# A change to a kernel

A Trainium2 kernel in raw Bass. Each change is traced through the code before it is run; then its result is given, and at the end why.

## The inputs

From the reference program:

~~~python
D_MODEL = 1024
BATCH = 1
SEQ = 512
DEPTH = 2
D_CONV = D_MODEL
CONV_WIDTH = 3
RET_HEADS = 4
RET_QK_DIM = 128
RET_V_DIM = 256
RET_QK = RET_HEADS * RET_QK_DIM
RET_V = RET_HEADS * RET_V_DIM
CHUNK = 128
ROPE_BASE = 10000.0
D_FF = 4 * D_MODEL
EPS = 1e-6
MAX_START = 1024
IN_SIZES = (D_CONV, D_CONV, D_CONV, RET_QK, RET_QK, RET_V, RET_V, D_MODEL, D_MODEL)
D_IN = 3 * D_CONV + 2 * RET_QK + 2 * RET_V + 2 * D_MODEL
DEPTH_2 = 1
GRID_W = 64
CTX_LEN = 256
N_MIXERS = 2
N_MOD = 6
NORM_EPS = 1e-6
NA_HEADS = 16
NA_HEAD_DIM = D_MODEL // NA_HEADS
NA_WIN_H = 8
NA_WIN_W = 16
HY_FILTER_WIDTH = 64
HY_EMB_DIM = 33
HY_BANDS = (HY_EMB_DIM - 1) // 2
HY_SHORT_WIDTH = 3
HY_DECAY_TARGET = 1e-2
HY_SHORT_DECAY_PCT = 0.3
HY_LONG_DECAY_PCT = 1.5
D_FF_2 = 2816
FFN_CONV_WIDTH = 3
_drawn_inputs = setup_inputs
def setup_inputs(seed=0):
    out = dict(first_inputs(seed))
    for name, value in second_inputs(seed + 1).items():
        if name != "x":
            out[name + "_2"] = value
    return out
def setup_inputs(seed=0):
    import zlib
    import numpy as np
    out = dict(_drawn_inputs(seed))
    spreads = {}
    factors = {'ret_norm': 6.576,
     'norm_final': 2.727,
     'l0_norm1_2': 7.842,
     'l0_na_q_gain_2': 8.0,
     'l0_na_k_gain_2': 8.0,
     'l0_na_rpb_2': 8.0,
     'l0_ffn_conv_b_2': 31.567,
     'l0_norm2_2': 8.0}
    for name, (base, spread) in spreads.items():
        noise = np.random.default_rng([zlib.crc32(name.encode()), seed]).standard_normal(out[name].shape)
        drawn = base * np.exp(spread * noise) if base else spread * noise
        out[name] = __import__('jax').numpy.asarray(drawn.astype(out[name].dtype))
    for name, factor in factors.items():
        out[name] = (out[name] * factor).astype(out[name].dtype)
    return out
~~~

## The kernel

This version passes the check below. Parts that the changes do not touch are left out, as marked.

~~~python
from contextlib import ExitStack
import numpy as np
import concourse.bass as bass
from concourse import mybir
F32 = mybir.dt.float32
F32R = mybir.dt.float32r
I32 = mybir.dt.int32
ACT = mybir.ActivationFunctionType
ALU = mybir.AluOpType
AX_X = mybir.AxisListType.X
P = 128
D = 1024
DT = D // P
S = 512
DEPTH = 2
EPS = 1e-6
RING = 4
BLK = DT * P
LOW_COLS = 2 * P
RH, RQK, RV = 4, 128, 256
TOK = S // P
ROPE_BASE = 10000.0
FF = 4 * D
FF_GROUPS = FF // D
V_WIDE = 512
V_TILES = D // V_WIDE
QK_JOBS = 2 * RH
V_JOBS = RH * RV // P
G_JOBS = RH * RV // P
PAIR_JOBS = 2 * DT
CONV_JOBS = 3 * DT
O_JOBS = DT
JOB_V = 0
JOB_QK = JOB_V + V_JOBS
JOB_G = JOB_QK + QK_JOBS
# ... lines 36 to 42 stand in the diff
LAYER_JOBS = JOB_FF + FF_GROUPS * FF_GROUP_JOBS
TILE_H = 0
TILE_V = TILE_H + DT
TILE_QK = TILE_V + V_JOBS
TILE_OG = TILE_QK + QK_JOBS
TILE_BZ = TILE_OG + DT
TILE_MIX = TILE_BZ + DT
TILE_H2 = TILE_MIX + DT
TILE_FF = TILE_H2 + DT
LAYER_TILES = TILE_FF + FF_GROUPS * DT
EV_G = 0
EV_RET = EV_G + G_JOBS
EV_MIX = EV_RET + DT
EV_LAYER = EV_MIX + DT
MOD_TILES = 6 * DT
MOD_LAYER = MOD_TILES // DEPTH
MOD_GROUP = MOD_LAYER // FF_GROUPS
MOD_CTX = 2 * DT // FF_GROUPS
MOD_REST = MOD_GROUP - MOD_CTX
MOD_ORDER = [t for g in range(FF_GROUPS) for t in
             [g * MOD_CTX + s for s in range(MOD_CTX)] + [2 * DT + g * MOD_REST + s for s in range(MOD_REST)]]
MOD_ORDER += range(2 * DT + FF_GROUPS * MOD_REST, MOD_TILES)
CTX = 256
GRID_W, GRID_H = 64, S // 64
NH, HD = 16, 64
WIN = 16
CT = CTX // P
TILES = NH // 2
STEPS = TOK
KEYS = 256
KEY0 = [0, 64, 192, 256]
KIND = [0, 1, 1, 2]
REAL = [slice(0, 192), slice(0, KEYS), slice(64, KEYS)]
REAL_KEYS = [s.stop - s.start for s in REAL]
MASKS = sum(REAL_KEYS)
MASK_OFF = [0, REAL_KEYS[0], REAL_KEYS[0] + REAL_KEYS[1]]
UNIT_KEYS = KEYS + CTX
HEAD_KEYS = S + CTX
BIAS_SLOTS = 3
BIAS_LEN = 3 * KEYS
REACH_COLS = 32
REACH = REACH_COLS * GRID_H
TOEPLITZ_OFF = [REACH - 192, 0, 0]
V_STARTS = [0, 64, 192, 320, 384]
VA, VB, VC, VD, VE, VX0, VX1 = range(7)
CHUNK_COLS = [[KEYS, KEYS + P, 64, 0], [KEYS, KEYS + P, 0, 128], [KEYS, KEYS + P, 128, 0], [KEYS, KEYS + P, 64, 128]]
SHARED_V = [VB, VD]
OWN_V = [[(VA, slice(0, 64)), (VC, slice(0, P))], [(VC, slice(0, P)), (VE, slice(64, P))]]
MASKED = 1e30
# ... lines 92 to 111 left out
PAR_N1 = PAR_FINAL + DT
PAR_N2 = PAR_N1 + DT
PAR_QG = PAR_N2 + DT
PAR_KG = PAR_QG + 1
PAR_CONV2 = PAR_KG + 1
PAR_CB2 = PAR_CONV2 + 3 * FF2_T
PAR_BMOD = PAR_CB2 + FF2_T
PAR_BCTX = PAR_BMOD + 2 * MOD_TILES
PAR_FREQ = PAR_BCTX + 4 * DT
PAR_COND = PAR_FREQ + 1
PARAMS = -(-(PAR_COND + 2 * DT) // 8) * 8
HALF_PI = float(np.pi / 2)
PI_LOW = 3.1415925
INV_2PI = float(1.0 / (2.0 * np.pi))
TWO_PI_1 = 6.28125
TWO_PI_2 = 1.9350051879882812e-03
TWO_PI_3 = float(2 * np.pi - 6.28125 - 1.9350051879882812e-03)
ROUND_MAGIC = 12582912.0
def build(nc, x, ctx_in, weights, mod_weights, params, positions, decay, key_mask, rpb, block_ones, ident, out):
    ROUNDS = weights.shape[0] // RING
    X_PARTS, X_PART = DT // 2, 2
    LATE = 2
    ctx = ExitStack()
    with ctx:
        sem = lambda name: ctx.enter_context(nc.semaphore(name))
        KB = 1024
        base = -(-nc.sbuf_base // 64) * 64
        def at(name, offset, shape, dt=F32):
            return nc.alloc_sbuf_tensor_at(name, [P, *shape], dt, offset=base + offset)
        def pair(name, offset):
            return (at(name + "_hi", offset, [DT, S], F32R), at(name + "_lo", offset + 16 * KB, [DT, S], F32R),
                    at(name + "_hi_f", offset, [DT, S]), at(name + "_lo_f", offset + 16 * KB, [DT, S]))
        X = at("X", 0, [DT, S])
        H_hi, H_lo, Hf, Hlf = pair("H", 16 * KB)
        A_hi, A_lo, Af, Alf = pair("A", 48 * KB)
        B_hi, B_lo, Bf, Blf = pair("B", 80 * KB)
        C_hi, C_lo, Cf, Clf = pair("C", 112 * KB)
        w_raw = at("w_raw", 144 * KB, [RING, BLK])
        w_hi = at("w_hi", 160 * KB, [RING, BLK], F32R)
        w_lo = at("w_lo", 176 * KB, [RING, BLK], F32R)
        decay_sb = at("decay_sb", 192 * KB, [RH, S])
        rope = at("rope", 200 * KB, [2, S])
        par = at("par", 204 * KB, [PARAMS])
        ones = at("ones", 204 * KB + 4 * PARAMS, [P])
        mod = at("mod", 204 * KB + 4 * PARAMS + 512, [2 * MOD_TILES])
        cond = at("cond", 204 * KB + 4 * PARAMS + 512 + 8 * MOD_TILES, [DT, 2])
        eps = at("eps", 204 * KB + 4 * PARAMS + 512 + 8 * MOD_TILES + 64, [1])
        small = at("small", 204 * KB + 4 * PARAMS + 512 + 8 * MOD_TILES + 96, [8])
        mod_ctx = at("mod_ctx", 204 * KB + 4 * PARAMS + 512 + 8 * MOD_TILES + 320, [4 * DT])
# ... lines 161 to 167 stand in the diff
        w5_hi = at("w5_hi", 48 * KB, [BLK], F32R)
        w5_lo = at("w5_lo", 52 * KB, [BLK], F32R)
        shift_parts = at("shift_parts", 220 * KB, [DT, 2], F32R)
        up_shift = at("up_shift", 220 * KB + 64, [2])
        turns = at("turns", 128 * KB, [2, S])
        E = at("E", 104 * KB, [4, S])
        ROOT, SUMSQ = 2, 3
        SQUARES = (2, 0)
        ctx_acc = at("ctx_acc", 106 * KB, [MOD_CTX, P])
        mod_w = at("mod_w", 80 * KB, [MOD_GROUP, BLK])
        ST = at("ST", 112 * KB, [3, 2, S], F32R)
        st_tmp = at("st_tmp", 124 * KB, [2, S])
        V_hi = at("V_hi", 80 * KB, [TOK, RH * RV], F32R)
        V_lo = at("V_lo", 96 * KB, [TOK, RH * RV], F32R)
        z_pos = at("z_pos", 124 * KB, [S], I32)
        z = at("z", 48 * KB, [2, S + 4])
        HC_hi = at("HC_hi", 48 * KB, [DT, CTX], F32R)
        HC_lo = at("HC_lo", 56 * KB, [DT, CTX], F32R)
        HC_lo_f = at("HC_lo_f", 56 * KB, [DT, CTX])
        ctx_sb = at("ctx_sb", 64 * KB, [DT, CTX])
        both_gains = at("both_gains", 211 * KB + 64, [2 * DT])
        weigh_roots = at("weigh_roots", 211 * KB + 128, [DT])
        eps_sq = at("eps_sq", 211 * KB + 192, [1])
        SUM1, SQUARES1 = 2, (0, 1)
        q_hi = at("q_hi", 96 * KB, [2, S], F32R)
        q_lo = at("q_lo", 100 * KB, [2, S], F32R)
        q_lo_f = at("q_lo_f", 100 * KB, [2, S])
        k_hi = at("k_hi", 104 * KB, [2 * HEAD_KEYS + S - CTX], F32R)
        k_lo = at("k_lo", 110 * KB, [2 * HEAD_KEYS + S - CTX], F32R)
        k_lo_f = at("k_lo_f", 110 * KB, [2 * HEAD_KEYS + S - CTX])
        v_sb = at("v_sb", 116 * KB, [2, 7, P])
        prob = at("prob", 123 * KB, [2, S])
        pt = at("pt", 127 * KB, [2, 4, 2, P])
        toeplitz = at("toeplitz", 135 * KB, [2, REACH])
        mask_sb = at("mask_sb", 137 * KB, [MASKS])
        block_sb = at("block_sb", 137 * KB + 4 * MASKS, [P])
        ident_sb = at("ident_sb", 221 * KB, [P])
        sq_q = at("sq_q", 137 * KB + 4 * (MASKS + 2 * P), [S])
        sq_kc = at("sq_kc", 139 * KB + 4 * (MASKS + 2 * P), [CTX])
        sq_k = at("sq_k", 78 * KB, [S])
        vt = at("vt", 94 * KB, [S])
        bias = at("bias", 192 * KB, [BIAS_SLOTS * BIAS_LEN + CTX])
        vt_ctx = at("vt_ctx", 203 * KB, [CTX])
        ctx_sq = at("ctx_sq", 72 * KB, [DT, CTX])
        ctx_sum = at("ctx_sum", 218 * KB, [CTX])
        ctx_root = at("ctx_root", 219 * KB, [CTX])
        gated = at("gated", 192 * KB, [2, S + 2])
        conv = at("conv", 197 * KB, [2, S])
        gains = at("gains", 204 * KB + 4 * PARAMS + 512 + 8 * MOD_TILES + 128, [3 * DT + 8])
        stat = at("stat", 204 * KB + 4 * PARAMS + 512 + 8 * MOD_TILES + 256, [12])
        MIN, SUM, INV, IDLE = 0, 2, 4, 6
        CTX_BANK, SUM_BANK, SCORE_BANKS, TURN_BANK, OUT_BANK = 2, 3, (4, 5), 6, 7
# ... lines 220 to 229 stand in the diff
        jobs_done = sem("jobs_done")
        bank_free = sem("bank_free")
        tiles_ready = sem("tiles_ready")
        ev_ready = sem("ev_ready")
        ss_ready = sem("ss_ready")
        ms_ready = sem("ms_ready")
        rt_ready = sem("rt_ready")
        h_scaled = sem("h_scaled")
        h_high = sem("h_high")
        sc_ready = sem("sc_ready")
        st_ready = sem("st_ready")
        pv_done = sem("pv_done")
        o_copied = sem("o_copied")
        var_ready = sem("var_ready")
        squares_added = sem("squares_added")
        dev_ready = sem("dev_ready")
        x_loaded = [sem(f"x_loaded{j}") for j in range(X_PARTS)]
        x_squared = sem("x_squared")
        sq_done = sem("sq_done")
        mod_read = sem("mod_read")
        both_ready = sem("both_ready")
        weights_ready = sem("weights_ready")
        sq1_done = sem("sq1_done")
        u_ready = sem("u_ready")
        ss1_ready = sem("ss1_ready")
        last_squared = sem("last_squared")
        wo_high = sem("wo_high")
        wo_squared = sem("wo_squared")
        wo_parts = sem("wo_parts")
        shift_split = sem("shift_split")
        shift_mm = sem("shift_mm")
        scaled_up = sem("scaled_up")
        ms1_ready = sem("ms1_ready")
        rt1_ready = sem("rt1_ready")
        ctx_loaded = sem("ctx_loaded")
        ctx_squared = sem("ctx_squared")
        par_loaded = sem("par_loaded")
        positions_loaded = sem("positions_loaded")
        first_low = sem("first_low")
        first_split = sem("first_split")
        decay_loaded = sem("decay_loaded")
        angles_ready = sem("angles_ready")
        sines_ready = sem("sines_ready")
        cond_sig = sem("cond_sig")
        mod_loaded = sem("mod_loaded")
        mod_summed = sem("mod_summed")
        mod_used = sem("mod_used")
        mod_reduced = sem("mod_reduced")
        ident_loaded = sem("ident_loaded")
# ... lines 279 to 327 left out
        def g_kept(m):
            return early[:, m, :] if m < EARLY_G else Cf[:, m, :]
# ... lines 330 to 337 left out
        def head_bias(head, kind):
            o = (head % BIAS_SLOTS) * BIAS_LEN + kind * KEYS
            own = bias[:, o:o + KEYS]
# ... lines 341 to 344 left out
        def _(sp):
# ... lines 346 to 374 left out
            for m in range(DT):
                sp.wait_ge(bank_free, ROUNDS * RING - DT + RING + m + 1)
# ... lines 377 to 379 left out
        def _(pool):
# ... lines 381 to 394 left out
            for L in range(DEPTH):
                core = L * LAYER_JOBS + JOB_G + EARLY_G + RING - 1
# ... lines 397 to 399 left out
                for h in range(RH):
                    pool.wait_ge(o_copied, L * RH + (h + 1))
                    nc.gpsimd.tensor_tensor(Alf[:, h, :], Alf[:, h, :], Alf[:, RH + h, :],
# ... lines 403 to 406 left out
            def head_biases(head):
# ... lines 408 to 413 left out
                for kind in range(3):
# ... lines 415 to 417 left out
                    last = nc.gpsimd.tensor_tensor(
                        bias[:, o:o + n], mask_sb[:, MASK_OFF[kind]:MASK_OFF[kind] + n],
# ... lines 420 to 438 left out
        def _(pe):
# ... lines 440 to 443 left out
            def job(n, q, hi, lo, tiles, kt=DT, bank=None):
                pe.wait_ge(w_lo_ready, n + 1)
                pe.wait_ge(bank_free, n + 1)
# ... lines 447 to 456 left out
            def norm_sum(v, by_token=False):
                pe.wait_ge(ss_ready, v + 1)
                if by_token:
                    if v:
                        pe.wait_ge(mod_reduced, v // 2 * FF_GROUPS)
                    for t in range(TOK):
                        nc.tensor.matmul(ps[:, TOKEN_BANK, 2 * t:2 * t + 2], E[:, SUMSQ, t * P:(t + 1) * P],
                                         ones[:, 0:2], start=True, stop=True)
                nc.tensor.matmul(ps[:, NORM_BANK, :], ones[:, :], E[:, SUMSQ, :], start=True,
                                 stop=True).then_inc(ms_ready, 1)
            def value_jobs(L, n0, tiles):
                pe.wait_ge(bank_free, n0 + RING)
                for i in range(V_JOBS // RING):
                    if i == 1:
                        pe.wait_ge(rt_ready, 2 * L + 1)
                        if L:
                            pe.wait_ge(mod_read, L)
                    for q in range(RING):
                        if i == 0 and q == (2 if L else 3):
                            norm_sum(2 * L, True)
                        halves = L == 0 and i == 0 and q < 2
                        if halves:
                            pe.wait_ge(first_low, q + 1)
                        else:
                            pe.wait_ge(w_lo_ready, n0 + i * RING + (q + 1))
                        for kk in range(V_TILES):
                            if halves and kk == 1:
                                pe.wait_ge(w_lo_ready, n0 + (q + 1))
                            k = q * V_TILES + kk
                            pe.wait_ge(tiles_ready, tiles + (k + 1))
                            for t in range(TOK):
                                mm = product(ps[:, i * TOK + t, :],
                                             (H_hi[:, k, t * P:(t + 1) * P], H_lo[:, k, t * P:(t + 1) * P]),
                                             [w[:, q, kk * V_WIDE:(kk + 1) * V_WIDE] for w in (w_hi, w_lo)],
                                             k == 0, k == DT - 1)
                        mm.then_inc(jobs_done, 1)
            def attention(L, n):
                def g_job(m):
                    job(n + JOB_G + m, m % RING, H_hi, H_lo, L * LAYER_TILES + TILE_H,
                        bank=EARLY_BANKS[m] if m < EARLY_G else None)
                def scores(u):
                    h, j = divmod(u, TOK)
                    if j == 0:
                        pe.wait_ge(tiles_ready, L * LAYER_TILES + TILE_QK + 2 * (h + 1))
                    if u >= 3:
                        pe.wait_ge(st_ready, L * 16 + (u - 2))
                    k_tile = slice(j * P, (j + 1) * P)
                    product(ps[:, RET_BANKS[u % 3], 0:S - j * P], (A_hi[:, RH + h, k_tile], A_lo[:, RH + h, k_tile]),
                            (A_hi[:, h, j * P:S], A_lo[:, h, j * P:S]), True, True).then_inc(sc_ready, 1)
# ... lines 506 to 511 stand in the diff
                        pe.wait_ge(o_copied, L * RH + (h - 1))
                    cols = S - j * P
                    for t in range(2):
                        v = slice((2 * h + t) * P, (2 * h + t + 1) * P)
                        mm = product(ps[:, O_BANKS[h % 2] + t, j * P:S], (V_hi[:, j, v], V_lo[:, j, v]),
                                     (ST[:, u % 3, 0, 0:cols], ST[:, u % 3, 1, 0:cols]), j == 0, j == TOK - 1)
                    mm.then_inc(pv_done, 1)
                def variance(h):
# ... lines 520 to 544 stand in the diff
            pe.sem_inc(mod_used, 1)
            for L in range(DEPTH):
                n = L * LAYER_JOBS
                tiles = L * LAYER_TILES
                value_jobs(L, n + JOB_V, tiles + TILE_H)
                jobs(n + JOB_QK, QK_JOBS, H_hi, H_lo, tiles + TILE_H)
                attention(L, n)
                jobs(n + JOB_CONV, CONV_JOBS, H_hi, H_lo, tiles + TILE_H)
                with pe.Fori(0, PAIR_JOBS // RING) as i:
                    for q in range(RING):
                        if q % 2 == 0:
                            job(n + JOB_RET + i * RING + q, q, H_hi, H_lo, tiles + TILE_H)
                        else:
                            job(n + JOB_RET + i * RING + q, q, C_hi, C_lo, tiles + TILE_OG)
                with pe.Fori(0, PAIR_JOBS // RING) as i:
                    for q in range(RING):
                        if q % 2 == 0:
                            job(n + JOB_MIX + i * RING + q, q, H_hi, H_lo, tiles + TILE_H)
                        else:
                            job(n + JOB_MIX + i * RING + q, q, B_hi, B_lo, tiles + TILE_BZ)
                jobs(n + JOB_O, O_JOBS, A_hi, A_lo, tiles + TILE_MIX)
                for g in range(FF_GROUPS):
                    hi, lo = ((A_hi, A_lo), (C_hi, C_lo))[g % 2]
                    ng = n + JOB_FF + g * FF_GROUP_JOBS
                    if g == 0:
                        job(ng, 0, H_hi, H_lo, tiles + TILE_H2)
                        norm_sum(2 * L + 1)
                        for m in range(1, DT):
                            job(ng + m, m % RING, H_hi, H_lo, tiles + TILE_H2)
                    elif L == DEPTH - 1 and g == FF_GROUPS - 1:
                        for m in range(DT):
                            job(ng + m, m % RING, H_hi, H_lo, tiles + TILE_H2)
                            if m == 3:
                                pe.wait_ge(ctx_ss_ready, 1)
                                nc.tensor.matmul(ps[:, NORM_BANK, 0:CTX], ones[:, :], ctx_sum[:, :], start=True,
                                                 stop=True).then_inc(ctx_ms_ready, 1)
                    else:
                        jobs(ng, DT, H_hi, H_lo, tiles + TILE_H2)
                    jobs(ng + DT, DT, hi, lo, tiles + TILE_FF + g * DT)
                    pe.wait_ge(mod_summed, L * FF_GROUPS + g + 1)
                    if L == 0 and g == 0:
                        pe.wait_ge(ident_loaded, 16)
                    pe.wait_ge(mod_reduced, L * FF_GROUPS + g)
                    summed = [mod_w[:, s, 0:P] for s in range(MOD_GROUP)]
                    if L == 0:
                        summed += [ctx_acc[:, s, :] for s in range(MOD_CTX)]
                    for s, src in enumerate(summed):
                        mm = nc.tensor.transpose(ps[:, MOD_BANK + s // TOK, s % TOK * P:(s % TOK + 1) * P], src,
                                                 ident_sb[:, :])
# ... lines 594 to 614 left out
            def dense_ctx(T, kind):
                n = job_of(T, kind)
                pe.wait_ge(w_lo_ready, n + 1)
                if kind == "k":
# ... lines 619 to 621 left out
                    if T == 0:
                        pe.wait_ge(bank_free, ATT_JOB - 1 + RING)
# ... lines 624 to 735 left out
            def pair_job(n, q0, ready, counted, hi, lo):
                pe.wait_ge(w_lo_ready, n + q0 + 2)
                pe.wait_ge(bank_free, n + q0 + 2)
# ... lines 739 to 745 left out
            def split_sum(v, last, count):
                pe.wait_ge(ss_ready, v + 1)
                nc.tensor.matmul(ps[:, NORM_BANK, :], ones[:, :], E[:, SUMSQ, :], start=True, stop=False)
                pe.wait_ge(last, count)
                nc.tensor.matmul(ps[:, NORM_BANK, :], ones[:, :], E[:, 0, :], start=False,
# ... lines 751 to 756 left out
            nc.tensor.matmul(ps[:, TOKEN_BANK, :], ones[:, :], early[:, SUM1, :], start=True,
# ... lines 758 to 851 left out
            pe.wait_ge(bank_free, WO_JOB + WO_AHEAD + 2)
# ... lines 853 to 874 left out
        def _(act):
# ... lines 876 to 897 left out
            def gate(r, s, src, dst):
                act.wait_ge(bank_free, r * RING + (s + 1 + RING))
# ... lines 900 to 905 left out
            def root(v, dst, by_token=False):
                act.wait_ge(ms_ready, v + 1)
                if by_token:
                    nc.scalar.activation(token_rstd[:, :], ps[:, TOKEN_BANK, 0:2 * TOK], ACT.Sqrt, bias=eps[:, :],
                                         scale=1.0 / D)
                nc.scalar.activation(dst, ps[:, NORM_BANK, :], ACT.Sqrt, bias=eps[:, :],
# ... lines 912 to 915 left out
            def final_parts(n, m):
                act.wait_ge(bank_free, n + m + RING + 1)
                nc.scalar.activation(E[:, SQUARES[m % 2] if m else SUMSQ, :], X[:, m, :], ACT.Square,
                                     scale=weigh_roots[:, m:m + 1]).then_inc(sq_done, 1)
                nc.scalar.activation(early[:, SQUARES1[m % 2] if m else SUM1, :], X[:, m, :], ACT.Square).then_inc(sq1_done, 1)
                nc.scalar.activation(in_columns(Hlf[:, m, :]), by_column(X[:, m, :]), ACT.Copy,
                                     scale=both_gains[:, m:m + 1]).then_inc(u_ready, 1)
            def stream_parts(n, m, base, L):
                act.wait_ge(bank_free, n + m + RING + 1)
# ... lines 925 to 934 left out
            def ctx_high(m):
                act.wait_ge(hc_scaled, m + 1)
                nc.scalar.activation(HC_hi[:, m, :], HC_lo_f[:, m, :], ACT.Identity,
                                     bias=vector(SH1, m, 1)).then_inc(hc_high, 1)
            def high_parts(v, shift, between=None):
                for m in range(DT):
                    act.wait_ge(h_scaled, v * DT + (m + 1))
                    nc.scalar.activation(H_hi[:, m, :], Hlf[:, m, :], ACT.Identity,
                                         bias=vector(shift, m)).then_inc(h_high, 1)
                    if between is not None and m == DT - 2:
                        ahead_at(between)
            def first_half(q, half):
                if half == 0:
                    act.wait_ge(w_loaded[q], 16)
                cols = slice(half * V_WIDE, (half + 1) * V_WIDE)
                nc.scalar.activation(w_hi[:, q, cols], w_raw[:, q, cols],
                                     ACT.Copy).then_inc(w_hi_ready if half else first_split, 1)
            act.wait_ge(par_loaded, 16)
            for j in range(X_PARTS):
                part = slice(j * X_PART, (j + 1) * X_PART)
                act.wait_ge(x_loaded[j], 16)
                for m in range(j * X_PART, (j + 1) * X_PART):
                    stream_high(m, PAR_NORM1, 0)
                    if j < 2:
                        first_half(j, m % X_PART)
                if j == 2:
                    first_high(j)
                if j:
                    part = slice((j - 1) * X_PART, j * X_PART)
                    nc.scalar.activation(Af[:, part, :], X[:, part, :], ACT.Square).then_inc(x_squared, 1)
            part = slice((X_PARTS - 1) * X_PART, DT)
            nc.scalar.activation(Af[:, part, :], X[:, part, :], ACT.Square).then_inc(x_squared, 1)
            nc.scalar.activation(cond[:, :, :], par[:, PAR_COND:PAR_COND + 2 * DT], ACT.Sigmoid).then_inc(cond_sig, 1)
            act.dma_start(decay_sb[:, :, :], decay).then_inc(decay_loaded, 16)
            act.dma_start(ident_sb[:, :], ident).then_inc(ident_loaded, 16)
            for L in range(DEPTH):
                r = L * (LAYER_JOBS // RING)
                norm_round(r + JOB_V // RING, 2 * L, True)
                if L == 0:
                    act.wait_ge(angles_ready, 1)
                    nc.scalar.activation(rope[:, 0, :], Cf[:, 4, :], ACT.Sin).then_inc(sines_ready, 1)
                    nc.scalar.activation(rope[:, 1, :], Cf[:, 5, :], ACT.Sin).then_inc(sines_ready, 1)
                phase(r + JOB_V // RING + 1, (V_JOBS + QK_JOBS) // RING - 1)
                def g_gate(m):
                    act.wait_ge(bank_free, L * LAYER_JOBS + JOB_G + m + 1 + RING)
                    kept = g_kept(m)
                    nc.scalar.activation(kept, kept, ACT.Silu).then_inc(ev_ready, 1)
                for m in range(EARLY_G):
                    ahead(r + JOB_G // RING, m)
                for m in range(EARLY_G):
                    g_gate(m)
                for h in range(RH):
                    act.wait_ge(pv_done, L * (RH * TOK) + TOK * (h + 1))
                    for t in range(2):
                        nc.scalar.activation(Clf[:, 2 * h + t, :], ps[:, O_BANKS[h % 2] + t, :], ACT.Copy)
# ... lines 990 to 996 stand in the diff
                    g_gate(m)
                phase(r + JOB_CONV // RING, CONV_JOBS // RING)
                phase(r + JOB_RET // RING, PAIR_JOBS // RING, gates(Af))
                phase(r + JOB_MIX // RING, PAIR_JOBS // RING, gates(Cf))
                for m in range(O_JOBS):
                    ahead(r + (JOB_O + m) // RING, m % RING)
                    stream_parts(L * LAYER_JOBS + JOB_O, m, PAR_NORM2, L)
                for g in range(FF_GROUPS):
                    rg = r + (JOB_FF + g * FF_GROUP_JOBS) // RING
                    act.wait_ge(mod_used, L * FF_GROUPS + g + 1)
                    act.dma_start(mod_w[:, :, :], mod_weights[L * FF_GROUPS + g]).then_inc(mod_loaded, 16)
                    if g == 0:
                        norm_round(rg, 2 * L + 1)
                        phase(rg + 1, DT // RING - 1)
                    elif L == DEPTH - 1 and g == FF_GROUPS - 1:
                        act.wait_ge(both_ready, 1)
                        nc.scalar.activation(weigh_roots[:, :], both_gains[:, DT:2 * DT], ACT.Sqrt).then_inc(weights_ready, 1)
                        act.wait_ge(jobs_done, ATT_JOB - FF_GROUP_JOBS + RING)
                        act.dma_start(ctx_sb[:, :, :], ctx_in).then_inc(ctx_loaded, 16)
                        for m in range(DT):
                            ahead(rg + m // RING, m % RING)
                            if m == 0:
                                act.wait_ge(ctx_loaded, 16)
                                nc.scalar.activation(ctx_sq[:, :, :], ctx_sb[:, :, :], ACT.Square).then_inc(ctx_squared, 1)
                            if m == 3:
                                act.wait_ge(ctx_ms_ready, 1)
                                nc.scalar.activation(ctx_root[:, :], ps[:, NORM_BANK, 0:CTX], ACT.Sqrt, bias=eps[:, :],
                                                     scale=1.0 / D).then_inc(ctx_rt_ready, 1)
                            if m >= 6:
                                ctx_high(m - 6)
                    else:
                        phase(rg, DT // RING)
                    if g < FF_GROUPS - 1:
                        phase(rg + DT // RING, DT // RING)
                    else:
                        for m in range(DT):
                            ahead(rg + (DT + m) // RING, m % RING)
                            if L < DEPTH - 1:
                                stream_parts(rg * RING + DT, m, PAR_NORM1, L + 1)
                            else:
                                if m < 6:
                                    ctx_high(2 + m)
                                final_parts(rg * RING + DT, m)
            act.wait_ge(jobs_done, ATT_JOB + RING)
            act.wait_ge(mod_used, DEPTH * FF_GROUPS + 1)
            act.dma_start(mask_sb[:, :], key_mask).then_inc(late_loaded, 16)
            act.dma_start(block_sb[:, :], block_ones).then_inc(late_loaded, 16)
            for side in range(2):
                act.dma_start(toeplitz[:, side, :], rpb[side]).then_inc(toep_loaded[side], 16)
# ... lines 1046 to 1062 left out
            def head_roots(T, kind):
                act.wait_ge(sum_ready[kind], T + 1)
                src = ctx_sums(T) if kind == "kc" else ps[:, SUM_BANK, :]
                nc.scalar.activation(squared[kind][:, :], src, ACT.Sqrt, bias=eps[:, :],
                                     scale=1.0 / HD).then_inc(root_ready[kind], 1)
            def exponential(g, head):
                act.wait_ge(min_ready, 2 * g + head + 1)
                nc.scalar.activation(prob[:, head, :], prob[:, head, :], ACT.Exp,
                                     bias=stat[:, MIN + head:MIN + head + 1], scale=-1.0,
# ... lines 1072 to 1084 left out
            nc.scalar.activation(in_columns(rstd_sq[:, :]), by_column(ps[:, NORM_BANK, :]), ACT.Sqrt, bias=eps_sq[:, :],
# ... lines 1086 to 1089 left out
            nc.scalar.activation(rstd[:, :], ps[:, TOKEN_BANK, :], ACT.Sqrt, bias=eps[:, :],
# ... lines 1091 to 1145 left out
            def wo_parts_high(m):
                act.wait_ge(bank_free, WO_JOB + m + RING + 1)
# ... lines 1148 to 1160 left out
            for g, kt in enumerate(FF2_GROUPS):
                def gate(r, i, s):
# ... lines 1163 to 1165 left out
                    if isinstance(r, int) and r == FF2_ROUND and t == 0:
                        act.wait_ge(scaled_up, 1)
                        nc.scalar.activation(gated[:, 0, 1:S + 1], E[:, 0, :], ACT.Identity,
                                             bias=up_shift[:, 0:1]).then_inc(ev_ready, 1)
# ... lines 1170 to 1174 left out
                    nc.scalar.activation(conv[:, t, :], conv[:, t, :], ACT.Gelu,
                                         bias=par[:, bass.ds(m + PAR_CB2, 1)]).then_inc(ev_ready, 1)
# ... lines 1177 to 1192 left out
        def _(dve):
# ... lines 1194 to 1219 left out
            def add_to_stream(r, i, q):
                job_done(r, q)
                m = i * RING + q
                V.tensor_tensor(X[:, m, :], X[:, m, :], ps[:, q, :], ALU.add).then_inc(bank_free, 1)
# ... lines 1224 to 1227 left out
            def finish_last(m):
# ... lines 1229 to 1234 left out
                if m:
                    last = V.tensor_tensor(early[:, SUM1, :], early[:, SUM1, :], early[:, SQUARES1[m % 2], :], ALU.add)
# ... lines 1237 to 1246 left out
            V.memset(ones[:, :], 1.0)
            V.memset(eps[:, :], EPS)
# ... lines 1249 to 1319 left out
            for L in range(DEPTH):
# ... lines 1321 to 1330 left out
                for i in range(V_JOBS // RING):
                    job_done(r + (JOB_V // RING + i), RING - 1)
                    for t in range(TOK):
# ... lines 1334 to 1340 left out
                                                   token_rstd[:, 2 * t:2 * t + 1], ALU.add, ALU.mult)
                        if i == 0:
                            last.then_inc(bank_free, 2)
                        cols = slice(i * 512, (i + 1) * 512)
                        split(Cf[:, 0, :], V_hi[:, t, cols], V_lo[:, t, cols])
                    if i == 0:
                        dve.wait_ge(sines_ready, 2)
                        for a in range(2):
                            V.tensor_tensor(turns[:, a, :], rope[:, a, :], rstd[:, :], ALU.mult)
                fence()
                dve.wait_ge(decay_loaded, 16)
                def gate_in(r, q, dst):
                    job_done(r, q)
                    V.tensor_tensor(dst, ps[:, q, :], rstd[:, :], ALU.mult).then_inc(bank_free, 1)
                for i in range(QK_JOBS // RING):
                    for q in range(RING):
                        job_done(r + JOB_QK // RING + i, q)
                        half = P // 2
                        V.tensor_tensor(Cf[:, 0, :], ps[:, q, :], turns[:, 0, :], ALU.mult)
                        V.tensor_tensor(Cf[half:P, 1, :], ps[0:half, q, :], turns[0:half, 1, :], ALU.mult)
                        V.tensor_tensor(Cf[0:half, 1, :], ps[half:P, q, :], turns[half:P, 1, :],
                                        ALU.mult).then_inc(bank_free, 1)
                        fence()
                        m = (q % 2) * RH + (i * RING + q) // 2
                        V.tensor_tensor(Alf[:, m, :], Cf[:, 0, :], Cf[:, 1, :], ALU.add)
                        split(Alf[:, m, :], A_hi[:, m, :], A_lo[:, m, :])
                def g_in(m):
                    job_done(r + (JOB_G + m) // RING, m % RING)
                    bank = EARLY_BANKS[m] if m < EARLY_G else m % RING
                    V.tensor_tensor(g_kept(m), ps[:, bank, :], rstd[:, :], ALU.mult).then_inc(bank_free, 1)
                def decayed(u):
                    h, j = divmod(u, TOK)
                    n = S - j * P
                    dve.wait_ge(sc_ready, L * (RH * TOK) + (u + 1))
                    if u >= 3:
                        dve.wait_ge(pv_done, L * (RH * TOK) + (u - 2))
                    V.tensor_tensor(st_tmp[:, u % 2, 0:n], ps[:, RET_BANKS[u % 3], 0:n], decay_sb[:, h, 0:n], ALU.mult)
                    split(st_tmp[:, u % 2, 0:n], ST[:, u % 3, 0, 0:n], ST[:, u % 3, 1, 0:n], st_ready)
                def head_inverse(h):
                    dve.wait_ge(dev_ready, L * RH + (h + 1))
                    V.reciprocal(root_of(h), root_of(h))
                    fence()
                def gated_head(m):
                    V.scalar_tensor_tensor(out=Bf[:, 6, :], in0=Clf[:, m, :], scalar=column(PAR_RET + m, L),
                                           in1=root_of(m // 2), op0=ALU.mult, op1=ALU.mult)
                    fence()
                    dve.wait_ge(ev_ready, L * EV_LAYER + (EV_G + m + 1))
                    V.tensor_tensor(Clf[:, m, :], g_kept(m), Bf[:, 6, :], ALU.mult)
                    if m == 0:
# ... lines 1390 to 1398 stand in the diff
                    if m % 2 == 0:
                        head_inverse(m // 2)
                    gated_head(m)
                    if m + EARLY_G < G_JOBS:
                        g_in(m + EARLY_G)
                V.memset(z[:, :, 0:2], 0.0)
                with dve.Fori(0, DT // RING) as i:
                    for t in range(RING):
                        s = 3 * t
                        rs = lambda s: r + JOB_CONV // RING + i * 3 + s // RING
                        m = i * RING + t
                        job_done(rs(s), s % RING)
                        V.tensor_tensor(Af[:, 3, :], ps[:, s % RING, :], rstd_sq[:, :], ALU.mult).then_inc(bank_free, 1)
                        fence()
                        job_done(rs(s + 1), (s + 1) % RING)
                        V.tensor_tensor(z[:, t % 2, 2:S + 2], Af[:, 3, :], ps[:, (s + 1) % RING, :],
                                        ALU.mult).then_inc(bank_free, 1)
                        fence()
                        V.tensor_scalar(Af[:, 4, :], z[:, t % 2, 2:S + 2], column(PAR_CONV + 2 * DT, L, m), None, ALU.mult)
                        fence()
                        V.scalar_tensor_tensor(out=Af[:, 5, :], in0=z[:, t % 2, 1:S + 1],
                                               scalar=column(PAR_CONV + DT, L, m), in1=Af[:, 4, :],
                                               op0=ALU.mult, op1=ALU.add)
                        fence()
                        V.scalar_tensor_tensor(out=Af[:, 4, :], in0=z[:, t % 2, 0:S],
                                               scalar=column(PAR_CONV, L, m), in1=Af[:, 5, :],
                                               op0=ALU.mult, op1=ALU.add)
                        fence()
                        V.tensor_tensor(Af[:, 4, :], Af[:, 4, :], rstd[:, :], ALU.mult)
                        fence()
                        job_done(rs(s + 2), (s + 2) % RING)
                        V.tensor_tensor(Blf[:, m, :], Af[:, 4, :], ps[:, (s + 2) % RING, :],
                                        ALU.mult).then_inc(bank_free, 1)
                        split(Blf[:, m, :], B_hi[:, m, :], B_lo[:, m, :])
                with dve.Fori(0, PAIR_JOBS // RING) as i:
                    for q in range(0, RING, 2):
                        gate_in(r + JOB_RET // RING + i, q, Af[:, q, :])
                        dve.wait_ge(ev_ready, L * EV_LAYER + i * 2 + (EV_RET + q // 2 + 1))
                        job_done(r + JOB_RET // RING + i, q + 1)
                        V.tensor_tensor(Alf[:, i * 2 + q // 2, :], Af[:, q, :], ps[:, q + 1, :],
                                        ALU.mult).then_inc(bank_free, 1)
                with dve.Fori(0, PAIR_JOBS // RING) as i:
                    for q in range(0, RING, 2):
                        m = i * 2 + q // 2
                        gate_in(r + JOB_MIX // RING + i, q, Cf[:, q, :])
                        dve.wait_ge(ev_ready, L * EV_LAYER + i * 2 + (EV_MIX + q // 2 + 1))
                        job_done(r + JOB_MIX // RING + i, q + 1)
                        V.tensor_tensor(Cf[:, 4, :], Cf[:, q, :], ps[:, q + 1, :], ALU.mult).then_inc(bank_free, 1)
                        fence()
                        V.tensor_tensor(Alf[:, m, :], Cf[:, 4, :], Alf[:, m, :], ALU.add)
                        split(Alf[:, m, :], A_hi[:, m, :], A_lo[:, m, :])
# ... lines 1450 to 1466 left out
                def ff_up(rg, hi, lo, lo_f, context=False):
                    with dve.Fori(0, 1 if context else DT // RING) as i:
                        for s in range(DT if context else RING):
# ... lines 1470 to 1481 left out
                            V.tensor_tensor(E[:, q % 2, :], ps[:, q, :], rstd[:, :], ALU.mult).then_inc(bank_free, 1)
# ... lines 1483 to 1524 left out
                for g in range(FF_GROUPS):
                    rg = r + (JOB_FF + g * FF_GROUP_JOBS) // RING
                    ff_up(rg, *((A_hi, A_lo, Alf) if g % 2 == 0 else (C_hi, C_lo, Clf)),
# ... lines 1528 to 1594 left out
            V.memset(bias[:, BIAS_SLOTS * BIAS_LEN:], 0.0)
            for slot in range(BIAS_SLOTS):
                V.memset(bias[:, slot * BIAS_LEN + REAL[0].stop:slot * BIAS_LEN + KEYS], MASKED)
                V.memset(bias[:, slot * BIAS_LEN + 2 * KEYS:slot * BIAS_LEN + 2 * KEYS + REAL[2].start], MASKED)
# ... lines 1599 to 1688 left out
            dve.sem_inc(bank_free, ATT_JOBS)
# ... lines 1690 to 1700 left out
            for i in range(DT // RING):
                for q in range(RING):
# ... lines 1703 to 1705 left out
                    V.scalar_tensor_tensor(out=by_column(X[:, m, :]), in0=in_columns(ps[:, bank, :]),
                                           scalar=vector(G1, m), in1=by_column(X[:, m, :]), op0=ALU.mult,
                                           op1=ALU.add).then_inc(bank_free, 1)
# ... lines 1709 to 1720 left out
            V.tensor_tensor(E[:, 1, :], ps[:, 1, :], E[:, ROOT, :], ALU.mult).then_inc(bank_free, 2)
            r, m0 = FF2_ROUND, 0
            for g, kt in enumerate(FF2_GROUPS):
                hi, lo, lo_f = ((A_hi, A_lo, Alf), (B_hi, B_lo, Blf))[g % 2]
                def pair(i, t):
# ... lines 1726 to 1741 left out
                    else:
                        job_done(r + i, 2 * t + 1)
                        V.tensor_tensor(lo_f[:, k, :], conv[:, t, :], ps[:, 2 * t + 1, :], ALU.mult).then_inc(bank_free, 2)
# ... lines 1745 to 1753 left out
                for i in range(DT // RING):
                    for q in range(RING):
# ... lines 1756 to 1759 left out
                        add.then_inc(bank_free, 1)
# ... lines 1761 to 1766 left out
def hybrid_stream(w_in, w_conv_out, w_ret_out, w_o, w_up, w_down):
    t = tiles_of(w_in)
    conv_b, conv_c, conv_u = t[0:DT], t[DT:2 * DT], t[2 * DT:3 * DT]
    at = 3 * DT
    qk = t[at:at + QK_JOBS].reshape(2, RH, P, D).transpose(1, 0, 2, 3).reshape(QK_JOBS, P, D)
    v = w_in[:, (at + QK_JOBS) * P:(at + QK_JOBS + V_JOBS) * P]
    v = v.reshape(-1, V_TILES, P, V_JOBS * P // V_WIDE, V_WIDE).transpose(3, 0, 2, 1, 4).reshape(-1, P, D)
    g = t[at + QK_JOBS + V_JOBS:at + QK_JOBS + V_JOBS + G_JOBS]
    gate_a, gate_b = t[-2 * DT:-DT], t[-DT:]
    both = lambda *parts: np.stack(parts, 1).reshape(-1, P, D)
# ... lines 1777 to 1781 left out
def decay_table():
    log_gamma = np.log1p(-np.exp2(-5.0 - np.arange(RH)))
# ... lines 1784 to 1861 left out
~~~

## The check

Each version is built for the chip and then run in the instruction-level simulator with its race detector on. The run must end, and the outputs must be finite and agree with the reference within bounds. A version can fail by a data race, a semaphore race, a deadlock, NaN or inf, wrong values, a read of memory that it has not written, or a refusal by the build. The simulator fills memory that was never written with NaN and refuses most reads of bytes that still belong to an earlier tile.

## Change 1, to the kernel above

~~~diff
--- before.py
+++ after.py
@@ -36,7 +36,7 @@
 JOB_CONV = JOB_G + G_JOBS
 JOB_RET = JOB_CONV + CONV_JOBS
 JOB_MIX = JOB_RET + PAIR_JOBS
-EARLY_G = 2
+EARLY_G = 4
 JOB_O = JOB_MIX + PAIR_JOBS
 JOB_FF = JOB_O + O_JOBS
 FF_GROUP_JOBS = 2 * DT
@@ -161,7 +161,7 @@
         rstd = at("rstd", 207 * KB, [S])
         rstd_sq = at("rstd_sq", 209 * KB, [S])
         token_rstd = at("token_rstd", 211 * KB, [2 * TOK])
-        early = at("early", 212 * KB, [2 * EARLY_G, S])
+        early = at("early", 212 * KB, [EARLY_G, S])
         root_of = lambda h: Alf[:, RH + h, :]
         wo_hi = at("wo_hi", 212 * KB, [BLK], F32R)
         wo_lo = at("wo_lo", 216 * KB, [BLK], F32R)
@@ -220,10 +220,10 @@
         ps = ctx.enter_context(nc.psum_tensor("ps", [P, 8, 512], F32))
         NORM_BANK, MOD_BANK, TOKEN_BANK = 4, 5, 6
         mod_turns = ps[:, MOD_BANK:MOD_BANK + 3, :].rearrange("p b (s n) -> p (b s) n", n=P)
-        RET_BANKS, VAR_BANK = (4, 5, 1), 0
+        RET_BANKS, VAR_BANKS = (4, 5, 1), (0, 0, 0, 4)
         O_BANKS = (2, 6)
         WO_BANK, SHIFT_BANK = 5, 6
-        EARLY_BANKS = (0, 6)
+        EARLY_BANKS = (0, 2, 6, 7)
         w_loaded = [sem(f"w_loaded{q}") for q in range(RING)]
         w_hi_ready = sem("w_hi_ready")
         w_lo_ready = sem("w_lo_ready")
@@ -506,6 +506,8 @@
                 def values(u):
                     h, j = divmod(u, TOK)
                     pe.wait_ge(st_ready, L * 16 + (u + 1))
+                    if u == 0:
+                        pe.wait_ge(bank_free, n + JOB_G + 2 + RING)
                     if u == TOK:
                         pe.wait_ge(bank_free, n + JOB_G + EARLY_G + RING)
                     if j == 0 and h >= 2:
@@ -520,25 +522,24 @@
                     pe.wait_ge(squares_added, L * RH + (h + 1))
                     if h:
                         pe.wait_ge(dev_ready, L * RH + h)
-                    nc.tensor.matmul(ps[:, VAR_BANK, :], ones[:, :], Alf[:, h, :], start=True,
+                    nc.tensor.matmul(ps[:, VAR_BANKS[h], :], ones[:, :], Alf[:, h, :], start=True,
                                      stop=True).then_inc(var_ready, 1)
                 units = RH * TOK
                 g_job(0)
                 scores(0)
                 scores(1)
-                g_job(1)
+                for m in range(1, EARLY_G):
+                    g_job(m)
                 for u in range(units):
                     if u + 2 < units:
                         scores(u + 2)
                     values(u)
                     if u % TOK == 2 and u > TOK:
                         variance(u // TOK - 1)
-                pe.wait_ge(o_copied, L * RH + (RH - 1))
-                g_job(2)
+                pe.wait_ge(dev_ready, L * RH + (RH - 1))
+                g_job(EARLY_G)
                 variance(RH - 1)
-                g_job(3)
-                pe.wait_ge(dev_ready, L * RH + RH)
-                for m in range(4, G_JOBS):
+                for m in range(EARLY_G + 1, G_JOBS):
                     g_job(m)
             pe.sem_inc(jobs_done, RING)
             pe.sem_inc(bank_free, RING)
@@ -990,7 +991,7 @@
                         sq = nc.scalar.activation(Alf[:, h + RH * t, :], ps[:, O_BANKS[h % 2] + t, :], ACT.Square)
                     sq.then_inc(o_copied, 1)
                     act.wait_ge(var_ready, L * RH + (h + 1))
-                    nc.scalar.activation(root_of(h), ps[:, VAR_BANK, :], ACT.Sqrt, bias=eps[:, :],
+                    nc.scalar.activation(root_of(h), ps[:, VAR_BANKS[h], :], ACT.Sqrt, bias=eps[:, :],
                                          scale=1.0 / RV).then_inc(dev_ready, 1)
                 for m in range(EARLY_G, G_JOBS):
                     ahead(r + (JOB_G + m) // RING, m % RING)
@@ -1390,9 +1391,11 @@
                         dve.wait_ge(pv_done, (L + 1) * (RH * TOK))
                     split(Clf[:, m, :], C_hi[:, m, :], C_lo[:, m, :])
                 g_in(0)
+                g_in(1)
                 decayed(0)
                 decayed(1)
-                g_in(1)
+                for m in range(2, EARLY_G):
+                    g_in(m)
                 for u in range(2, RH * TOK):
                     decayed(u)
                 for m in range(G_JOBS):
~~~

### Trace

1. The diff, hunk by hunk.
 - `EARLY_G` 2 to 4: moves every loop over early gate jobs, plus the Pool `core` bound.
 - `early`: `[2 * EARLY_G, S]` to `[EARLY_G, S]`, SBUF at 212 KB.
 - `VAR_BANK` 0 becomes `VAR_BANKS` (0, 0, 0, 4); `EARLY_BANKS` (0, 6) becomes (0, 2, 6, 7).
 - PE `values`: a new wait at u == 0 on `bank_free`.
 - PE `variance` bank; order of g jobs in `attention`; one `o_copied` and one `dev_ready` wait removed, a `dev_ready` wait of RH - 1 added.
 - ACT: square root reads `VAR_BANKS[h]`.
 - DVE: `g_in(1)` before `decayed(0)`, `g_in(2)` and `g_in(3)` after `decayed(1)`.

2. Space for `early`. Before: 4 rows of 2 KB; after: 4 rows of 2 KB, 212 to 220 KB. No growth. Rows 2 and 3 now hold gates. Other tenants of 216 to 220 KB are `wo_lo`, `ctx_sum`, `ctx_root` and the late `SUM1` row, all used after the last layer's gates are consumed. `g_in(m)` writes each row before ACT's Silu, which waits `bank_free` for that job. Closed.

3. The numbers for `bank_free`. JOB_G = 16. It starts at RING = 4. The V jobs add 2 for each of 4 token tiles, so 12 after V. QK job k (bank k % 4) adds 1, giving 13 + k. So QK4 gives 17, QK5 gives 18, QK6 gives 19 and QK7 gives 20. Then `g_in(0)` to `g_in(3)` give 21 to 24 (layer 0).

4. Does each early gate job find its bank free? `job` waits `pe.wait_ge(bank_free, n + 1)`.
 - m = 0: bank 0, waits 17, so QK4 (bank 0) has been read. Good.
 - m = 2: bank 6, waits 19. Bank 6 last held V tile t = 2 of i = 1, read before any QK read. Good.
 - m = 3: bank 7, waits 20. Also behind the V reads. In layer 1 the mod transposes in bank 7 lie behind `pe.wait_ge(mod_reduced, v // 2 * FF_GROUPS)` in `norm_sum`.
 - m = 1: bank 2, n = 17, waits 18. That covers QK5, which sat in bank 1. Bank 2 held QK6, released only at 19. This one stays open for step 5.

5. Can some other wait cover QK6 before `g_job(1)` writes bank 2? The PE order is QK7, `g_job(0)`, `scores(0)`, `scores(1)`, `g_job(1)`.
 - QK7 waits `bank_free` 16; `g_job(0)` waits 17.
 - `scores(0)` waits `tiles_ready` for `TILE_QK + 2`, the first two QK tiles only. `scores(1)` has j = 1 and u < 3, so no wait at all.
 - `g_job(1)` waits `w_lo_ready` 18, a weight slot whose reuse concerns QK5's weights, not DVE's reading of bank 2; the producers' lines are left out. The H tiles were ready long before.
 - The new `pe.wait_ge(bank_free, n + JOB_G + 2 + RING)` is in `values(0)`, after `g_job(1)`.
 DVE meanwhile reads QK6 by three instructions: `V.tensor_tensor(Cf[:, 0, :], ps[:, q, :], turns[:, 0, :], ALU.mult)` and two half-partition ones, q = 2, the last with the increment to 19. At the point where `bank_free` is 18, DVE still has the add and split of QK5 to issue, then the reads of QK6. PE is released by 18. Nothing printed orders PE's write of bank 2 after these reads. The rest of `job` (447 to 456) is left out; the former table put m = 1 in bank 6, for which 18 sufficed.
 The Trainium skill's page on PSUM says that a TensorE write and a VectorE read of the same bank and quadrant at once is a collision, and the hardware does not arbitrate. Here the write would also replace unread QK6 products with gate products. Finding: an unordered pair on PSUM bank 2, in both layers.

6. `values(0)` writes banks 2 and 3. It waits 16 + 2 + 4 = 22, so `g_in(0)` and `g_in(1)` have read; QK7 in bank 3 was freed at 20. `values(4)` writes banks 6 and 7 and waits 24, all four early gates read. Both close.

7. Does the new DVE order stall? `g_in(0)` and `g_in(1)` need jobs G0 and G1, which PE issues before any wait on `st_ready`. `decayed(0)` needs `scores(0)`, issued earlier. `g_in(2)` and `g_in(3)` need G2 and G3, issued before `values(0)`; G3 waits 20, from the QK loop. `scores(3)`, issued after `values(0)`, waits `st_ready` 1, given by `decayed(0)`. No cycle.

8. Variances. Heads 0, 1 and 2 go to bank 0 at u = 6, 10, 14; G0's read was covered by 22, and each waits `dev_ready` of the previous head. Head 3 goes to bank 4, last used by `scores(15)`; `values(15)` waits `st_ready` 16, so `decayed(15)` has read it. ACT's square root uses the same table.

9. Tail. `g_job(4)` writes bank 0 after `dev_ready` 3, so ACT has read variance 2. `g_job(5)` in bank 1 follows `decayed(14)` through `st_ready`. `g_job(6)` and `g_job(7)` in banks 2 and 3 follow ACT's head 2 copies, which precede its third `dev_ready` on ACT; this also covers the removed `o_copied` wait. The removed `dev_ready` 4 guarded bank 0 against variance 3, which is now in bank 4. Bank 4's next writer, `norm_sum(2 * L + 1)`, needs stream work far behind head 3. Closed.

10. Kept gates 4 to 7 go to Cf rows 4 to 7, over ST and `st_tmp`. `g_in(4)` comes after `gated_head(0)`, where DVE waits for `pv_done` of all 16 units. ACT's gates 4 to 7 wait 25 to 28. Ordered.

11. Weighing. All moved waits in the attention tail hold. The one hole is `g_job(1)` in bank 2 with a wait meant for bank 1, short by one `bank_free`. A detector that goes by ordering should report PE's write against DVE's reads on any schedule; if timing kept them apart the values would still be right, so the race is the likely first failure, ahead of wrong values.

Verdict before the run: it fails with a data race (chance of passing: 9 in 100).

### Result

The version failed with a data race.

~~~text
PsumBankConflict: PSUM bank conflict (core 0): PE WRITE(ps) and the earlier DVE READ(ps) both use PSUM bank 2, partitions 0-31, and nothing orders them: the earlier instruction is DVE instruction #127 and engine PE is only synchronized with DVE instructions through #122.
Prior Instruction I-12504 : DVE TensorTensor out=[dt.float32@C_hi_f_64_set+262656:[[4096, 64], [1, 512]]] in=[dt.float32@ps_set+1024:[[4096, 64], [1, 512]], dt.float32@turns_88_set+512:[[1024, 64], [1, 512]]] op=AluOpType.mult 
Current Instruction I-1269 :  PE Matmult wait:S[tiles_ready]>=1 out=[dt.float32@ps_set+1024:[[4096, 128], [1, 512]]] in=[dt.float32r@H_hi_50_set:[[4096, 128], [1, 512]], dt.float32r@w_hi_67_set+1024:[[4096, 128], [1, 128]]] start_tensor_calc=True stop_tensor_calc=False tile_size=(128, 128) tile_position=(0, 0) 
~~~

## Trying a fix

Steps 4 and 5 found this fault. The PE Matmult into `ps_set+1024` is `g_job(1)` in bank 2; the DVE TensorTensor with `turns_88_set+512` is #127, a half-partition QK6 read, while PE is synchronized only through #122. A repair must supply `bank_free` 19 (`n + 19`) before that job.

~~~diff
--- before.py
+++ after.py
@@ -529,4 +529,5 @@
                 scores(0)
                 scores(1)
+                pe.wait_ge(bank_free, n + JOB_G - 1 + RING)
                 for m in range(1, EARLY_G):
                     g_job(m)
~~~

The new wait asks for n + 19, the increment on QK6's last read, before bank 2 is written; jobs 2 and 3 already wait 19 and 20 for banks 6 and 7. DVE reaches that increment without any early gate job, so no cycle arises, and later increments follow it on DVE. All bank assignments stay. The remaining risk is a fault hidden in left-out weight producers or in the Pool's `core` bound with `EARLY_G` 4. Chance of passing: 85 in 100.

The patched version passed the check.

The pass confirms that a wait of n + 19 cures the fault: G job 1 follows QK6's last read of bank 2, with no release counted beyond it. The bank moves and job order stay; what goes is G job 1's freedom to start at 18. Another place is the table: banks (0, 6, 2, 7), with the wait in `values(0)` raised to n + 23, which no run tested. So the sentence of the try that a repair must supply `bank_free` 19 before G job 1 is too strong. The patched version was not run on a chip.

## Why change 1 failed

A wait on `bank_free` protects a bank by itself only if its count includes the last read of that bank's former holder; otherwise another wait has to order that read. The rule comes from the counting order in the code. In the starting kernel G job 1 used bank 6, which no QK job holds, so 18 was enough. By the Trainium skill's page on PSUM, an overlap would raise an error and spoil data on a chip (not run).

The trace in hindsight. The forecast was right. Step 5 decided it, down to QK6's multiplies and G job 1. It left two places open, the lines of `job` not printed and the producers behind `w_lo_ready`; the result settles that neither orders this pair. The patched version passes with one added wait, so the check found no fault in the bank moves, the removed `o_copied` wait or the new variance bank that steps 6 to 10 closed. Layer 1, named in step 5, is not shown by the failing run's message; the added wait counts from `n` and so covers both layers.

To carry over. When a job moves to another PSUM bank while its counting wait stays the same, recount which earlier job last held the new bank and which semaphore value its last read gives; a wait sized for job-index order can be one release short.
